# A change to a kernel

A Trainium2 kernel in raw Bass. Each change is traced through the code before it is run; then its result is given, and at the end why.

## The inputs

From the reference program:

~~~python
D_MODEL = 2048
BATCH = 1
SEQ = 256
DEPTH = 1
CHUNK = 64
NORM_EPS = 1e-6
RWKV_HEAD_DIM = 64
RWKV_HEADS = D_MODEL // RWKV_HEAD_DIM
RWKV_DECAY_LORA = 96
RWKV_AAA_LORA = 96
RWKV_GATE_LORA = 256
RWKV_GN_EPS = 64e-5
GDN_HEAD_DIM = 128
GDN_HEADS = D_MODEL // GDN_HEAD_DIM
GDN_CONV = 4
D_FF = -(-8 * D_MODEL // (3 * 256)) * 256
RWKV_SPLITS = (D_MODEL, D_MODEL, D_MODEL, RWKV_DECAY_LORA, RWKV_AAA_LORA, RWKV_GATE_LORA)
RWKV_COLS = sum(RWKV_SPLITS)
IN_SPLITS = (RWKV_COLS, 3 * D_MODEL, D_MODEL, GDN_HEADS, GDN_HEADS, D_MODEL, D_MODEL)
IN_COLS = sum(IN_SPLITS)
kernel_name = 'hybrid_rwkv7_gdn_sandwich_block'
_drawn_inputs = setup_inputs
def setup_inputs(seed: int = 0) -> dict:
    key = jax.random.key(seed)
    ks = jax.random.split(key, 26)
    L, D = DEPTH, D_MODEL
    nrm = lambda kk, shape, s: s * jax.random.normal(kk, shape, jnp.float32)
    gain = lambda kk, shape: 1.0 + nrm(kk, shape, 0.05)
    dt = jnp.exp(jax.random.uniform(ks[21], (L, GDN_HEADS), jnp.float32, math.log(1e-3), math.log(1e-1)))
    return {
        'x': nrm(ks[0], (BATCH, SEQ, D), 1.0),
        'norm_mix_pre': gain(ks[1], (L, D)),
        'norm_mix_post': gain(ks[2], (L, D)),
        'norm_ffn_pre': gain(ks[3], (L, D)),
        'norm_ffn_post': gain(ks[4], (L, D)),
        'w_in': nrm(ks[5], (L, D, IN_COLS), D ** -0.5),
        'rwkv_mix': jax.random.uniform(ks[6], (L, RWKV_COLS), jnp.float32),
        'rwkv_w0': jnp.linspace(-5.0, 1.0, D, dtype=jnp.float32)[None, :] + nrm(ks[7], (L, D), 0.1),
        'rwkv_w2': nrm(ks[8], (L, RWKV_DECAY_LORA, D), 0.1 * RWKV_DECAY_LORA ** -0.5),
        'rwkv_a0': nrm(ks[9], (L, D), 0.1),
        'rwkv_a2': nrm(ks[10], (L, RWKV_AAA_LORA, D), 0.1 * RWKV_AAA_LORA ** -0.5),
        'rwkv_g2': nrm(ks[11], (L, RWKV_GATE_LORA, D), RWKV_GATE_LORA ** -0.5),
        'rwkv_k_k': 0.85 + nrm(ks[12], (L, D), 0.05),
        'rwkv_k_a': gain(ks[13], (L, D)),
        'rwkv_r_k': nrm(ks[14], (L, RWKV_HEADS, RWKV_HEAD_DIM), 0.1),
        'rwkv_ln_w': gain(ks[15], (L, D)),
        'rwkv_ln_b': nrm(ks[16], (L, D), 0.02),
        'gdn_conv_w': nrm(ks[17], (L, GDN_CONV, 3 * D), GDN_CONV ** -0.5),
        'gdn_a_log': jnp.log(jax.random.uniform(ks[18], (L, GDN_HEADS), jnp.float32, 1.0, 16.0)),
        'gdn_dt_bias': dt + jnp.log(-jnp.expm1(-dt)),
        'gdn_norm_w': gain(ks[19], (L, GDN_HEAD_DIM)),
        'w_out': nrm(ks[20], (L, D, D), D ** -0.5),
        'ffn_w_gate': nrm(ks[22], (L, D, D_FF), D ** -0.5),
        'ffn_w_up': nrm(ks[23], (L, D, D_FF), D ** -0.5),
        'ffn_w_down': nrm(ks[24], (L, D_FF, D), D_FF ** -0.5),
    }
def setup_inputs(seed=0):
    import zlib
    import numpy as np
    out = dict(_drawn_inputs(seed))
    spreads = {}
    factors = {'rwkv_w2': 8.0, 'rwkv_k_k': 4.411, 'rwkv_ln_b': 5.102}
    for name, (base, spread) in spreads.items():
        noise = np.random.default_rng([zlib.crc32(name.encode()), seed]).standard_normal(out[name].shape)
        drawn = base * np.exp(spread * noise) if base else spread * noise
        out[name] = jnp.asarray(drawn.astype(out[name].dtype))
    for name, factor in factors.items():
        out[name] = (out[name] * factor).astype(out[name].dtype)
    return out
~~~

## The kernel

This version passes the check below. Parts that the changes do not touch are left out, as marked.

~~~python
from contextlib import ExitStack
import math
import numpy as np
import concourse.bass as bass
from concourse import mybir
F32 = mybir.dt.float32
F32R = mybir.dt.float32r
I32 = mybir.dt.int32
ALU = mybir.AluOpType
ACT = mybir.ActivationFunctionType
AX = mybir.AxisListType
P = 128
D = 2048
T = 256
NT = T // P
KC = D // P
NU = D // P
CH = 64
# ... lines 19 to 29 left out
NORM_EPS = 1e-6
GN_EPS = 64e-5
KAPPA = math.exp(-0.5)
PW = 384
QU = 24
QL = 16
LW = 480
OW = (344, 344, 344, 344, 336, 336)
OAT = (0, 344, 688, 1032, 1376, 1712)
OP = len(OW)
OG = 7
OQ = OG * OP
QALL = QL + QU * NU
QBUF = 4
# ... lines 44 to 47 left out
NORM1, NORM2 = 14, 15
OMM, OKA, HW0, HA0 = 22, 25, 26, 27
NPAR = 28
class Steps:
    def __init__(self, sem, names):
        self.sem, self.names, self.n, self.next = sem, list(names), len(names), 0
        assert len(set(names)) == len(names)
    def at(self, name):
        assert self.names[self.next] == name, (name, self.names[self.next])
        self.next = (self.next + 1) % self.n
        return 1
    def after(self, name, unit=0, lag=0):
        return unit * self.n + (self.names.index(name) + 1 - lag * self.n)
    def step(self, name, ins):
        ins.then_inc(self.sem, self.at(name))
def rsqrt_names(tag):
    return [f"{tag}{i}" for i in range(11)]
def rsqrt(nc, dve, done, tag, unit, y, v, t, lag=0):
    names = iter(rsqrt_names(tag))
    def step(ins):
        name = next(names)
        done.step(name, ins)
        dve.wait_ge(done.sem, done.after(name, unit, lag))
    step(nc.vector.tensor_scalar(y.bitcast(I32), v.bitcast(I32), -0.5, 1597463007.0, ALU.mult, ALU.add))
    step(nc.vector.tensor_scalar(v, v, -0.5, None, ALU.mult))
    for _ in range(3):
        step(nc.vector.tensor_tensor(t, y, y, ALU.mult))
        step(nc.vector.tensor_tensor(t, t, v, ALU.mult))
        step(nc.vector.scalar_tensor_tensor(y, t, 1.5, y, ALU.add, ALU.mult))
def build(nc, a, out):
    with ExitStack() as ctx:
        def sb(name, shape, dt=F32, c=ctx):
            return c.enter_context(nc.sbuf_tensor(name, shape, dt))
        def sem(name):
            return ctx.enter_context(nc.semaphore(name))
        ps = ctx.enter_context(nc.psum_tensor("ps", [P, 8, 512], F32))
        xh = sb("xh", [P, KC, T], F32R)
        xl = sb("xl", [P, KC, T], F32R)
        ident = sb("ident", [P, P])
        par = sb("par", [P, NPAR, NU])
        par2 = par[:].rearrange("p a b -> p (a b)")
        keep = sb("keep", [P, KC, T])
        mixT = keep
        stage = sb("stage", [P, 3 * 8 * PW])
        hi_all = sb("hi_all", [P, QBUF * 2 * PW], F32R)
        lo_all = sb("lo_all", [P, QBUF * 2 * PW], F32R)
        early = sb("early", [P, 3 * D])
# ... lines 95 to 100 stand in the diff
        rows_in = sem("rows_in")
        tiles = sem("tiles")
        x_in = [sem(f"x_in{i}") for i in range(2)]
        masks_made = sem("masks_made")
        hi_ready, lo_ready = sem("hi_ready"), sem("lo_ready")
        quantum_done, pass_out = sem("quantum_done"), sem("pass_out")
# ... lines 107 to 115 left out
        hi, lo = ([x[:, 2 * PW * i:2 * PW * (i + 1)].rearrange("p (k n) -> p k n", k=2) for i in range(QBUF)]
# ... lines 117 to 172 left out
        def product(o, kc, t, high, low):
            xs = slice(t * P, (t + 1) * P)
# ... lines 175 to 177 left out
        def project(pe, u, q):
# ... lines 179 to 181 left out
            pe.wait_ge(lo_ready, count(u, q + 1))
# ... lines 183 to 185 left out
            last.then_inc(quantum_done, 1)
        def project_lora(pe, q):
            pe.wait_ge(lo_ready, count(None, q + 1))
            for t in range(NT):
                last = product(ps[:, 4 + t, 0:LW], q, t, split_of(hi, None, q), split_of(lo, None, q))
            last.then_inc(quantum_done, 1)
        def take_out(act, u, j):
            act.wait_ge(quantum_done, count(u, 8 * (j + 1)))
            for t in range(NT):
                last = nc.scalar.activation(pu[:, t, (j % 3) * PW:(j % 3 + 1) * PW], ps[:, 6 + t, 0:PW], ACT.Copy)
            last.then_inc(pass_out, 1)
# ... lines 197 to 203 stand in the diff
        def out_pass(n):
            return n // OG if n < OQ else n - OQ
        def out_columns(n):
            p = out_pass(n)
            return slice(OAT[p], OAT[p] + OW[p])
# ... lines 209 to 219 left out
        def out_quantum(n):
# ... lines 221 to 225 left out
            at = c.start - (OAT[4] if n >= OQ + 4 else 0)
            return tile[:, :, at:at + c.stop - c.start]
        def load_out_weights(sp):
            for j in range(2 * OP + 2):
                sp.wait_ge(lo_ready, QALL + out_last(j - 3) + 1 if j >= 3 else 24 * (NU - 1) + (4 * (10 + j) - 8))
                to = out_raw(j)
                if j < 2 * OP:
                    k0, cs = 8 * (j % 2), slice(OAT[j // 2], OAT[j // 2] + OW[j // 2])
# ... lines 234 to 256 left out
        def out_pe(pe, n, bank, kc0, first):
            pe.wait_ge(lo_ready, QALL + n + 1)
            w = OW[out_pass(n)]
            for k in range(2):
                kc = kc0 + k
                for t in range(NT):
                    xs, o = slice(t * P, (t + 1) * P), ps[:, bank + t, 0:w]
# ... lines 264 to 281 left out
        def take_part(act, p):
            act.wait_ge(quantum_done, QALL + OG * (p + 1))
            b = part_bank(p)
            nc.scalar.activation(part[:, :, OAT[p]:OAT[p] + OW[p]], ps[:, b:b + NT, 0:OW[p]], ACT.Copy).then_inc(pass_out, 1)
        def mix_hi(act, g):
            act.wait_ge(quantum_done, count(NU - 1, 17 + g))
            nc.scalar.activation(xh[:, 2 * g:2 * g + 2, :], mixT[:, 2 * g:2 * g + 2, :], ACT.Copy).then_inc(mixed_hi, 1)
        def mix_lo(dve, g):
            dve.wait_ge(mixed_hi, g + 1)
            nc.vector.tensor_tensor(xl[:, 2 * g:2 * g + 2, :], mixT[:, 2 * g:2 * g + 2, :],
                                    xh[:, 2 * g:2 * g + 2, :].bitcast(F32), ALU.subtract).then_inc(mixed_lo, 1)
        def out_sum_dve(dve, p):
            dve.wait_ge(quantum_done, QALL + OQ + p + 1)
# ... lines 295 to 300 stand in the diff
                if p + t:
                    act.wait_ge(out_square, NT * p + t)
                nc.scalar.activation(junk_out[:, 0:OW[p]], part[:, t, OAT[p]:OAT[p] + OW[p]], ACT.Square,
                                     accum_out=ssy[:, t, p:p + 1]).then_inc(out_square, 1)
        G8 = range(KC // 2)
        pre_dve = Steps(sem("pre_dve"), ["par", "var0"] + rsqrt_names("rs0_") + ["xs0", "var1"] + rsqrt_names("rs1_") + ["xs1"]
                        + [f"lo{g}" for g in G8]
                        + ["omm", "oka", "hw0", "ha0", "lomm0", "lomm1", "lomm2", "lomm3", "gnw"]
                        + ["shift0", "shift1", "shift2", "shift3", "tlg", "beta", "y", "ymax", "yabs", "sp", "g"])
# ... lines 310 to 341 stand in the diff
        lnw = mb("lnw", [P, P])
        lnb = mb("lnb", [P, P])
        def load_lora(eng, u):
            eng.dma_start(w2s[:], a["rwkv_w2"][0][:, bass.ds(u * P, P)]).then_inc(lora_in, 16)
            eng.dma_start(a2s[:], a["rwkv_a2"][0][:, bass.ds(u * P, P)]).then_inc(lora_in, 16)
        def load_gate(eng, u):
            g2 = a["rwkv_g2"][0].rearrange("(k p) n -> p k n", p=P)
            eng.dma_start(g2s[:], g2[:, :, bass.ds(u * P, P)]).then_inc(gate_in, 16)
        def load_lnw(eng, u):
            eng.dma_start(lnw[:], a["rwkv_ln_w"][0][bass.ds(u * P, P)].partition_broadcast(P)).then_inc(lnw_in, 16)
        def load_lnb(eng, u):
            eng.dma_start(lnb[:], a["rwkv_ln_b"][0][bass.ds(u * P, P)].partition_broadcast(P)).then_inc(lnb_in, 16)
        N_SMALL = 7
        N_ROWS = 14
        with ExitStack() as c1:
            def tb(name, shape, dt=F32):
                return sb(name, shape, dt, c1)
            xt = tb("xt", [P, NT, D])
            junk = tb("junk", [P, D])
            prow = [tb(f"prow{i}", [P, P]) for i in range(3)]
            ss = tb("ss", [P, NT])
# ... lines 363 to 456 left out
                            act.wait_ge(A.sem, A.after("ss0"))
# ... lines 458 to 512 left out
                    def step(name, ins):
                        D_.step(name, ins)
                        dve.wait_ge(D_.sem, D_.after(name))
                    dve.wait_ge(Pe.sem, Pe.after("par"))
                    step("par", nc.vector.tensor_copy(par2[:, 0:352], ps[:, 7, 0:352]))
# ... lines 518 to 561 left out
                    step("sp", nc.vector.scalar_tensor_tensor(sp2[:], sp2[:], 0.0, sp1[:], ALU.max, ALU.add))
# ... lines 563 to 575 left out
                    pe.wait_ge(D_.sem, D_.after("xs1"))
# ... lines 577 to 591 left out
        with ExitStack() as c2:
            def tb(name, shape, dt=F32):
                return sb(name, shape, dt, c2)
# ... lines 595 to 601 left out
            rkv, qkv, sq = rows_of(0, 3), rows_of(3, 3), rows_of(6, 3)
# ... lines 603 to 614 left out
            wlast = tb("wlast", [P, T // CH])
# ... lines 616 to 630 stand in the diff
            yc = tb("yc", [P, 6, BK // 2])
# ... lines 632 to 673 left out
            E, A, V, G = (Steps(m, names) for m, names in zip(front_sem, (pe_names, act_names, dve_names, pool_names)))
# ... lines 675 to 689 left out
                def after(steps, name):
                    wait(pe, steps, name, u, lag)
# ... lines 692 to 758 left out
                def after(steps, name):
                    wait(pe, steps, name, u)
# ... lines 761 to 946 left out
            def mix_act(act, u, prev, more):
# ... lines 948 to 963 left out
                def after(steps, name):
                    wait(act, steps, name, u)
# ... lines 966 to 1062 left out
                for b, even in enumerate(QUADS[0::2]):
                    fn(f"xf{b}", xt_[even, :, QUADS[1]], ps[even, 2, T:T + 6 * BK].rearrange("p (a j) -> p a j", a=6),
                       scale=-1.0)
# ... lines 1066 to 1070 left out
            def finish_act(act, u):
# ... lines 1072 to 1081 left out
                squares_act(act, u, 0)
                fill(OQ + QBUF - n_at[0])
# ... lines 1084 to 1089 stand in the diff
            def ts_v(steps, name, o, x, s1, s2, op0, op1=ALU.bypass):
                if s2 is None:
# ... lines 1092 to 1094 left out
            def stv_v(steps, name, o, x, s, y, op0=ALU.mult, op1=ALU.add):
# ... lines 1096 to 1099 left out
                def after(steps, name):
                    wait(dve, steps, name, u, lag)
# ... lines 1102 to 1123 left out
                def after(steps, name):
                    wait(dve, steps, name, u, lag)
                def done(name):
                    after(VB, name)
# ... lines 1128 to 1184 left out
                def after(steps, name):
                    wait(dve, steps, name, u)
                def done(name):
                    after(V, name)
# ... lines 1189 to 1340 left out
            def finish_dve(dve, u):
# ... lines 1342 to 1353 left out
                fill(OQ + QBUF - n_at[0])
                turn_dve(dve, u, 0)
                fill(1)
                for p in range(OP):
# ... lines 1358 to 1363 stand in the diff
                wait(pool, VB, "r10", u, lag)
                tt_g(GB, "on", oo[:], oo[:], rs[:, 4:6].unsqueeze(2).to_broadcast([P, NT, P]))
                wait(pool, GB, "on", u, lag)
                tt_g(GB, "onw", oo[:], oo[:], gnw[:].unsqueeze(1).to_broadcast([P, NT, P]))
# ... lines 1368 to 1370 left out
                def after(steps, name):
                    wait(pool, steps, name, u)
# ... lines 1373 to 1405 left out
            with nc.Block() as block:
                @block.sync
                def _(sp):
                    for u in range(1, NU):
                        load_unit_weights(sp, u)
                    load_out_weights(sp)
                    wait(sp, V, "xi", NU - 1)
                    wait(sp, E, "g", NU - 1)
# ... lines 1414 to 1419 stand in the diff
                        nc.gpsimd.memset(tile[:], 0.0)
                    mix_pool(pool, 0, False)
                    for u in range(1, NU):
                        mix_pool(pool, u, True)
                    output_pool(pool, NU - 1, 0)
                @block.scalar
                def _(act):
                    mix_act(act, 0, False, True)
                    for u in range(1, NU - 1):
                        mix_act(act, u, True, True)
                    mix_act(act, NU - 1, True, False)
                    finish_act(act, NU - 1)
                @block.vector
                def _(dve):
                    mix_dve(dve, 0, False, True)
                    for u in range(1, NU - 1):
                        mix_dve(dve, u, True, True)
                    mix_dve(dve, NU - 1, True, False)
                    finish_dve(dve, NU - 1)
                @block.tensor
                def _(pe):
                    mix_pe(pe, 0, False, True)
                    for u in range(1, NU - 1):
                        mix_pe(pe, u, True, True)
# ... lines 1444 to 1580 stand in the diff
                load_down(0, 0, QD - 4)
                load_down(1, 1, QD)
# ... lines 1583 to 1673 stand in the diff
                        for t in range(NT):
                            c0 = (k % 2) * T + t * P
# ... lines 1676 to 1681 stand in the diff
                        if q == 0 and not first:
# ... lines 1683 to 1705 stand in the diff
def kernel(**inputs):
# ... lines 1707 to 1718 left out
~~~

## The check

Each version is built for the chip and then run in the instruction-level simulator with its race detector on. The run must end, and the outputs must be finite and agree with the reference within bounds. A version can fail by a data race, a semaphore race, a deadlock, NaN or inf, wrong values, a read of memory that it has not written, or a refusal by the build. The simulator fills memory that was never written with NaN and refuses most reads of bytes that still belong to an earlier tile.

## Change 1, to the kernel above

~~~diff
--- before.py
+++ after.py
@@ -95,6 +95,8 @@
         x1 = early[:, 0:2 * D].rearrange("p (t n) -> p t n", t=NT)
         row = early[:, 2 * D:3 * D]
         ssy = sb("ssy", [P, NT, OP])
+        late = sb("late", [P, 17 * T])
+        scaled = late[:, 0:2 * D].rearrange("p (t n) -> p t n", t=NT)
         part = keep[:].rearrange("p a b -> p (a b)").rearrange("p (t n) -> p t n", t=NT)
         weights_in = [sem(f"weights_in{i}") for i in range(3)]
         small_in = sem("small_in")
@@ -197,7 +199,7 @@
         def pass_columns(u, j):
             return 3 * u + (3 + j)
         mixed_hi, mixed_lo = sem("mixed_hi"), sem("mixed_lo")
-        out_sum, out_square = sem("out_sum"), sem("out_square")
+        out_sum, out_square, out_scaled = sem("out_sum"), sem("out_square"), sem("out_scaled")
         x1_in, row_in = sem("x1_in"), sem("row_in")
         w_out3 = a["w_out"][0].rearrange("(kc p) n -> p kc n", p=P)
         junk_out = mb("junk_out", [P, OW[0]])
@@ -295,6 +297,13 @@
             dve.wait_ge(pass_out, 3 * NU + 2 + p + 1)
             cs, b = slice(OAT[p], OAT[p] + OW[p]), last_bank(p)
             nc.vector.tensor_tensor(part[:, :, cs], part[:, :, cs], ps[:, b:b + NT, 0:OW[p]], ALU.add).then_inc(out_sum, 1)
+        def out_scale_dve(dve, p):
+            if p == 0:
+                dve.wait_ge(row_in, 16)
+            dve.wait_ge(out_sum, p + 1)
+            cs = slice(OAT[p], OAT[p] + OW[p])
+            nc.vector.tensor_tensor(scaled[:, :, cs], part[:, :, cs], row[:, cs].unsqueeze(1).to_broadcast([P, NT, OW[p]]),
+                                    ALU.mult).then_inc(out_scaled, 1)
         def out_square_act(act, p):
             act.wait_ge(out_sum, p + 1)
             for t in range(NT):
@@ -310,32 +319,67 @@
         pre_act = Steps(sem("pre_act"), ["ss0", "ss1"] + [f"hi{g}" for g in G8]
                         + ["un0", "un1", "un2", "un3", "tlw", "tla", "tlg", "beta", "alog", "exp", "ln"])
         pre_pe = Steps(sem("pre_pe"), ["par"] + [f"x{g}" for g in G8] + ["lora"])
-        def transpose_x_pe(pe, done, src, read_out, groups=G8):
+        def transpose_x_pe(pe, done, src, read_out, groups=G8, bank=0):
             for g in groups:
                 if g >= 4:
                     pe.wait_ge(read_out.sem, read_out.after(f"lo{g - 4}"))
                 for k in range(2):
                     for t in range(NT):
-                        last = nc.tensor.transpose(ps[:, g % 4, k * T + t * P:k * T + (t + 1) * P],
+                        last = nc.tensor.transpose(ps[:, bank + g % 4, k * T + t * P:k * T + (t + 1) * P],
                                                    src[:, t, (2 * g + k) * P:(2 * g + k + 1) * P], ident[:])
                 done.step(f"x{g}", last)
-        def transpose_x_act(act, done, turned, weight, groups=G8):
+        def transpose_x_act(act, done, turned, weight, groups=G8, bank=0):
             for g in groups:
                 act.wait_ge(turned.sem, turned.after(f"x{g}"))
                 for k in range(2):
                     kc = 2 * g + k
-                    last = nc.scalar.activation(xh[:, kc, :], ps[:, g % 4, k * T:(k + 1) * T], ACT.Copy,
+                    last = nc.scalar.activation(xh[:, kc, :], ps[:, bank + g % 4, k * T:(k + 1) * T], ACT.Copy,
                                                 scale=par[:, weight, kc:kc + 1])
                 done.step(f"hi{g}", last)
-        def transpose_x_dve(dve, done, high, weight, groups=G8):
+        def transpose_x_dve(dve, done, high, weight, groups=G8, bank=0):
             for g in groups:
                 dve.wait_ge(high.sem, high.after(f"hi{g}"))
                 for k in range(2):
                     kc = 2 * g + k
                     last = nc.vector.scalar_tensor_tensor(
-                        xl[:, kc, :], ps[:, g % 4, k * T:(k + 1) * T], par[:, weight, kc:kc + 1],
+                        xl[:, kc, :], ps[:, bank + g % 4, k * T:(k + 1) * T], par[:, weight, kc:kc + 1],
                         xh[:, kc, :].bitcast(F32), ALU.mult, ALU.subtract)
                 done.step(f"lo{g}", last)
+        CB = 512
+        NB = D // CB
+        wr = stage[:, 0:16 * CB].rearrange("p (s k n) -> p s k n", s=4, k=4)
+        whi, wlo = ([x[:, 2 * CB * i:2 * CB * (i + 1)].rearrange("p (k n) -> p k n", k=2) for i in range(3)]
+                    for x in (hi_all, lo_all))
+        x2 = part
+        ffn_landed = [sem(f"ffn_in{i}") for i in range(4)]
+        ffn_hi, ffn_lo, ffn_used = sem("ffn_hi"), sem("ffn_lo"), sem("ffn_used")
+        wg = a["ffn_w_gate"][0].rearrange("(kc p) n -> p kc n", p=P)
+        wu = a["ffn_w_up"][0].rearrange("(kc p) n -> p kc n", p=P)
+        def ffn_quantum(q):
+            return wr[:, (q // 2) % 4, 2 * (q % 2):2 * (q % 2) + 2, :]
+        def load_ffn(sp, jb, f):
+            kc = 4 * (f % 4)
+            sp.dma_start(wr[:, f % 4, :, :], (wg if f < 4 else wu)[:, kc:kc + 4, bass.ds(jb * CB, CB)]
+                         ).then_inc(ffn_landed[f % 4], 16)
+        def stage_hi(act, n, b, src):
+            if not (isinstance(n, int) and n < 2):
+                act.wait_ge(ffn_used, n - 1)
+            nc.scalar.activation(whi[b], src, ACT.Copy).then_inc(ffn_hi, 1)
+        def stage_lo(dve, n, b, src):
+            dve.wait_ge(ffn_hi, n + 1)
+            nc.vector.tensor_tensor(wlo[b], src, whi[b].bitcast(F32), ALU.subtract).then_inc(ffn_lo, 1)
+        def stage_mm(pe, n, b, left_hi, left_lo, o, first, tokens=range(NT)):
+            pe.wait_ge(ffn_lo, n + 1)
+            for k in range(2):
+                for t in tokens:
+                    xs = slice(t * P, (t + 1) * P)
+                    nc.tensor.matmul(o(t), left_hi[:, k, xs], whi[b][:, k, :], start=first and k == 0, stop=False,
+                                     skip_group_check=True)
+                    nc.tensor.matmul(o(t), left_hi[:, k, xs], wlo[b][:, k, :], start=False, stop=False,
+                                     skip_group_check=True)
+                    last = nc.tensor.matmul(o(t), left_lo[:, k, xs], whi[b][:, k, :], start=False, stop=False,
+                                            skip_group_check=True)
+            return last
         w2s = mb("w2s", [LORA_W, P])
         a2s = mb("a2s", [LORA_A, P])
         g2s = mb("g2s", [P, 2, P])
@@ -616,15 +660,15 @@
             glast = tb("glast", [P, T // CH])
             dd = tb("dd", [P, NT, P])
             sqo = tb("sqo", [P, 2, T])
-            dm = tb("dm", [P, NT, 2, CH])
-            vt = tb("vt", [P, NT, P])
-            vb = tb("vb", [P, NT, P])
-            kd = tb("kd", [P, NT, P])
-            bt = tb("bt", [P, 2, T // CH, CH])
-            tr = tb("tr", [P, 6, 2, CH])
-            sl = tb("sl", [P, T // CH, 2, 2, CH])
-            sv = tb("sv", [P, T // CH, 2, CH])
-            uv = tb("uv", [P, T // CH, 2, CH])
+            def late_rows(at, n):
+                return late[:, at * T:(at + n) * T]
+            dm = late_rows(0, 1).rearrange("p (t a j) -> p t a j", t=NT, a=2)
+            vt, vb, kd = (late_rows(1 + i, 1).rearrange("p (t n) -> p t n", t=NT) for i in range(3))
+            bt = late_rows(4, 2).rearrange("p (h c j) -> p h c j", h=2, c=T // CH)
+            tr = late_rows(6, 3).rearrange("p (c a j) -> p c a j", c=6, a=2)
+            sl = late_rows(9, 4).rearrange("p (c h a j) -> p c h a j", c=T // CH, h=2, a=2)
+            sv = late_rows(13, 2).rearrange("p (c h j) -> p c h j", c=T // CH, h=2)
+            uv = late_rows(15, 2).rearrange("p (c h j) -> p c h j", c=T // CH, h=2)
             xi = tb("xi", [P, 6, BK])
             xs = tb("xs", [P, 6, BK])
             xt_ = tb("xit", [P, 6, CH])
@@ -1084,6 +1128,10 @@
                 turn_act(act, u, 0)
                 fill(OQ + OP - n_at[0])
                 for p in range(OP):
+                    if p == OP - 1:
+                        act.wait_ge(ffn_landed[0], 16)
+                        act.wait_ge(quantum_done, QALL + OQ + 4)
+                        stage_hi(act, 0, 0, ffn_quantum(0))
                     out_square_act(act, p)
             def tt_v(steps, name, o, x, y, op=ALU.mult):
                 steps.step(name, nc.vector.tensor_tensor(o, x, y, op))
@@ -1358,6 +1406,8 @@
                     out_sum_dve(dve, p)
                     if p == 0:
                         fill(1)
+                    out_scale_dve(dve, p)
+                stage_lo(dve, 0, 0, ffn_quantum(0))
             def tt_g(steps, name, o, x, y, op=ALU.mult):
                 steps.step(name, nc.gpsimd.tensor_tensor(o, x, y, op))
             def output_pool(pool, u, lag):
@@ -1414,6 +1464,9 @@
                     wait(sp, A, "kd1", NU - 1)
                     sp.dma_start(x1, a["x"][0].rearrange("(t p) n -> p t n", p=P)).then_inc(x1_in, 16)
                     sp.dma_start(row, a["norm_mix_post"][0].partition_broadcast(P)).then_inc(row_in, 16)
+                    for f, split in enumerate((OQ, OQ + 4, OQ + 4, OQ + OP)):
+                        sp.wait_ge(lo_ready, QALL + split)
+                        load_ffn(sp, 0, f)
                 @block.gpsimd
                 def _(pool):
                     for tile in clear:
@@ -1444,137 +1497,53 @@
                     mix_pe(pe, NU - 1, True, False)
                     finish_pe(pe, NU - 1)
         mix_ctx.close()
-        CB = 512
-        NB = D // CB
-        wr = stage[:, 0:16 * CB].rearrange("p (s k n) -> p s k n", s=4, k=4)
-        whi, wlo = ([x[:, 2 * CB * i:2 * CB * (i + 1)].rearrange("p (k n) -> p k n", k=2) for i in range(2)]
-                    for x in (hi_all, lo_all))
         ssx = sb("ssx", [P, NT])
         rr = sb("rr", [P, NT])
         rtm = sb("rtm", [P, NT])
-        x2 = part
-        class Stream:
-            def __init__(self, tag):
-                self.landed = [sem(f"{tag}_in{i}") for i in range(4)]
-                self.hi, self.lo, self.used = sem(f"{tag}_hi"), sem(f"{tag}_lo"), sem(f"{tag}_used")
-        def stage_hi(act, s, n, src):
-            if not (isinstance(n, int) and n < 2):
-                act.wait_ge(s.used, n - 1)
-            nc.scalar.activation(whi[s.par], src, ACT.Copy).then_inc(s.hi, 1)
-            s.par ^= 1
-        def stage_lo(dve, s, n, src):
-            dve.wait_ge(s.hi, n + 1)
-            nc.vector.tensor_tensor(wlo[s.par], src, whi[s.par].bitcast(F32), ALU.subtract).then_inc(s.lo, 1)
-            s.par ^= 1
-        def stage_mm(pe, s, n, left_hi, left_lo, o, first, last):
-            pe.wait_ge(s.lo, n + 1)
-            for k in range(2):
-                for t in range(NT):
-                    xs = slice(t * P, (t + 1) * P)
-                    nc.tensor.matmul(o(t), left_hi[:, k, xs], whi[s.par][:, k, :], start=first and k == 0, stop=False,
-                                     skip_group_check=True)
-                    nc.tensor.matmul(o(t), left_hi[:, k, xs], wlo[s.par][:, k, :], start=False, stop=False,
-                                     skip_group_check=True)
-                    mm = nc.tensor.matmul(o(t), left_lo[:, k, xs], whi[s.par][:, k, :], start=False,
-                                          stop=last and k == 1, skip_group_check=True)
-            mm.then_inc(s.used, 1)
-            s.par ^= 1
-        post_act = [f"sq{i}" for i in range(2 * NB)]
-        post_dve = ["sum", "var"] + rsqrt_names("p") + ["n0", "n1", "a0", "a1"]
-        def post_norm_dve(dve, V, sums, src, y, base, dst):
-            def done(name):
-                dve.wait_ge(V.sem, V.after(name))
-            V.step("sum", nc.vector.tensor_reduce(ssx[:], sums, AX.X, ALU.add))
-            done("sum")
-            V.step("var", nc.vector.tensor_scalar(ssx[:], ssx[:], 1.0 / D, NORM_EPS, ALU.mult, ALU.add))
-            done("var")
-            rsqrt(nc, dve, V, "p", 0, rr[:], ssx[:], rtm[:])
-            for t in range(NT):
-                V.step(f"n{t}", nc.vector.scalar_tensor_tensor(
-                    y[:, t, :].rearrange("p (n c) -> p n c", c=CB), src(t), rr[:, t:t + 1],
-                    row.rearrange("p (n c) -> p n c", c=CB), ALU.mult, ALU.mult))
-            for t in range(NT):
-                done(f"n{t}")
-                V.step(f"a{t}", nc.vector.tensor_tensor(dst[:, t, :], y[:, t, :], base[:, t, :], ALU.add))
-        with ExitStack() as c3:
-            y1 = sb("y1", [P, NT, D], F32, c3)
-            junk = sb("junk3", [P, D], F32, c3)
-            A = Steps(sem("out_act"), ["ss0", "ss1", "xs0", "xs1"] + [f"hi{g}" for g in G8])
-            V = Steps(sem("out_dve"), post_dve + ["v2"] + rsqrt_names("q") + [f"lo{g}" for g in G8])
-            E = Steps(sem("out_pe"), [f"x{g}" for g in G8])
-            with nc.Block() as block:
-                @block.scalar
-                def _(act):
-                    for t in range(NT):
-                        act.wait_ge(V.sem, V.after(f"a{t}"))
-                        if t:
-                            act.wait_ge(A.sem, A.after("ss0"))
-                        A.step(f"ss{t}", nc.scalar.activation(junk[:], x2[:, t, :], ACT.Square,
-                                                              accum_out=ssx[:, t:t + 1]))
-                    act.wait_ge(V.sem, V.after("q10"))
-                    for t in range(NT):
-                        A.step(f"xs{t}", nc.scalar.activation(y1[:, t, :], x2[:, t, :], ACT.Copy,
-                                                              scale=rr[:, t:t + 1]))
-                    transpose_x_act(act, A, E, NORM2)
-                @block.vector
-                def _(dve):
-                    dve.wait_ge(x1_in, 16)
-                    dve.wait_ge(row_in, 16)
-                    post_norm_dve(dve, V, ssy[:], lambda t: part[:, t, :].rearrange("p (n c) -> p n c", c=CB),
-                                  y1[:], x1, x2)
-                    dve.wait_ge(A.sem, A.after("ss1"))
-                    V.step("v2", nc.vector.tensor_scalar(ssx[:], ssx[:], 1.0 / D, NORM_EPS, ALU.mult, ALU.add))
-                    dve.wait_ge(V.sem, V.after("v2"))
-                    rsqrt(nc, dve, V, "q", 0, rr[:], ssx[:], rtm[:])
-                    transpose_x_dve(dve, V, A, NORM2)
-                @block.tensor
-                def _(pe):
-                    pe.wait_ge(A.sem, A.after("xs1"))
-                    transpose_x_pe(pe, E, y1, V)
+        half_rs = sb("half_rs", [P, NT])
+        gate_rs = sb("gate_rs", [P, NT])
         hidT = sb("hidT", [P, FKC, T])
         hh = [sb(f"hh{i}", [P, 2, T], F32R) for i in range(2)]
         hl = [sb(f"hl{i}", [P, 2, T], F32R) for i in range(2)]
-        tg_ = sb("ffn_tanh", [P, NT, CB])
-        gg = sb("ffn_gate", [P, NT, CB])
-        hid = sb("ffn_hidden", [P, NT, CB])
+        tg_, gg, hid = (late[:, NT * CB * i:NT * CB * (i + 1)].rearrange("p (t n) -> p t n", t=NT) for i in range(3))
+        whi.append(xh[:, 0:4, :].rearrange("p (k a) n -> p k (a n)", k=2))
+        wlo.append(xl[:, 0:4, :].rearrange("p (k a) n -> p k (a n)", k=2))
         y2 = x1
-        sq4 = sb("sq4", [P, NT, NB])
-        S = Stream("ffn")
+        sink = hidT[:, 0:8, :].rearrange("p (b a) c -> p b (a c)", b=NB)
         row2_in, result_out = sem("row2_in"), sem("result_out")
         tanh_done, gate_done, hidden_done = sem("tanh_done"), sem("gate_done"), sem("hidden_done")
         turned, stored = sem("turned"), sem("stored")
         down_in = [sem(f"down_in{i}") for i in range(2)]
         left_hi, left_lo = sem("left_hi"), sem("left_lo")
-        A = Steps(sem("ffn_act"), post_act)
-        V = Steps(sem("ffn_dve"), post_dve)
-        wg = a["ffn_w_gate"][0].rearrange("(kc p) n -> p kc n", p=P)
-        wu = a["ffn_w_up"][0].rearrange("(kc p) n -> p kc n", p=P)
+        down_sum, down_square = sem("down_sum"), sem("down_square")
+        A = Steps(sem("ffn_act"), [f"hi{g}" for g in G8] + ["ss0", "ss1"])
+        V = Steps(sem("ffn_dve"), ["sum", "var"] + rsqrt_names("p") + ["x0", "x1"]
+                  + [n for g in G8 for n in ([f"lo{g}", f"x{g + 2}"] if g < 6 else [f"lo{g}"])]
+                  + ["v2"] + rsqrt_names("q") + ["half", "gate"]
+                  + [n for t in range(NT) for n in [f"w{t}", f"var{t}"] + rsqrt_names(f"r{t}_") + [f"y{t}0", f"y{t}1"]])
+        E = Steps(sem("ffn_pe"), [f"x{g}" for g in G8])
         wd = a["ffn_w_down"][0].rearrange("(j k p) n -> j p k n", k=2, p=P)
         QF = 2 * (KC // 2)
         QD = QF * FB
         JD = FKC // 2
-        def quantum(q):
-            return wr[:, (q // 2) % 4, 2 * (q % 2):2 * (q % 2) + 2, :]
+        QE = QD + NB * (JD - 1)
         def down_quantum(s, b):
             return wr[:, 2 * s:2 * s + 2, :, :].rearrange("p k a c -> p k (a c)")[:, :, b * CB:(b + 1) * CB]
+        def tokens(t):
+            return ps[:].rearrange("p (n t) c -> p n t c", t=NT)[:, :, t, :]
         with nc.Block() as block:
             @block.sync
             def _(sp):
-                def load(jb, f, first):
-                    if not (first and f < 4):
-                        sp.wait_ge(S.lo, jb * QF + 2 * f - 6)
-                    w = wg if f < 4 else wu
-                    kc = 4 * (f % 4)
-                    sp.dma_start(wr[:, f % 4, :, :], w[:, kc:kc + 4, bass.ds(jb * CB, CB)]
-                                 ).then_inc(S.landed[f % 4], 16)
-                for f in range(8):
-                    load(0, f, True)
+                for f in range(4, 8):
+                    sp.wait_ge(ffn_lo, 2 * f - 6)
+                    load_ffn(sp, 0, f)
                 sp.dma_start(row, a["norm_ffn_post"][0].partition_broadcast(P)).then_inc(row2_in, 16)
                 with sp.Fori(1, FB) as jb:
                     for f in range(8):
-                        load(jb, f, False)
+                        sp.wait_ge(ffn_lo, jb * QF + 2 * f - 6)
+                        load_ffn(sp, jb, f)
                 def load_down(j, s, split):
-                    sp.wait_ge(S.lo, split)
+                    sp.wait_ge(ffn_lo, split)
                     src = wd[j] if isinstance(j, int) else wd[bass.ds(j, 1)].rearrange("o p k n -> p (o k) n")
                     sp.dma_start(wr[:, 2 * s:2 * s + 2, :, :].rearrange("p k a c -> p k (a c)"), src
                                  ).then_inc(down_in[s], 16)
@@ -1583,91 +1552,177 @@
                 with sp.Fori(1, JD // 2) as jj:
                     for s in range(2):
                         load_down(jj * 2 + s, s, jj * (2 * NB) + (QD + (s + 1) * NB - 2 * NB))
-                sp.wait_ge(V.sem, V.after("a1"))
-                sp.dma_start(out[0].rearrange("(t p) n -> p t n", p=P), y2).then_inc(result_out, 16)
-                sp.wait_ge(result_out, 16)
+                for t in range(NT):
+                    for h in range(2):
+                        sp.wait_ge(V.sem, V.after(f"y{t}{h}"))
+                        cs = slice(h * D // 2, (h + 1) * D // 2)
+                        sp.dma_start(out[0][t * P:(t + 1) * P, cs], y2[:, t, cs]).then_inc(result_out, 16)
+                sp.wait_ge(result_out, 64)
             @block.scalar
             def _(act):
-                S.par = 0
                 def store(jb):
                     act.wait_ge(turned, jb + 1)
                     nc.scalar.activation(hidT[:, bass.ds(jb * 4, 4), :],
                                          ps[:, 4:6, :].rearrange("p a (k c) -> p (a k) c", c=T), ACT.Copy
                                          ).then_inc(stored, 1)
+                def high(g):
+                    transpose_x_act(act, A, E, NORM2, range(g, g + 1), 4)
                 def block_act(jb, first):
                     for q in range(QF):
-                        if q % 2 == 0:
-                            act.wait_ge(S.landed[(q // 2) % 4], jb * 32 + 16 * (q // 8 + 1))
-                        stage_hi(act, S, jb * QF + q, quantum(q))
+                        if not (first and q == 0):
+                            if q % 2 == 0:
+                                act.wait_ge(ffn_landed[(q // 2) % 4], jb * 32 + 16 * (q // 8 + 1))
+                            stage_hi(act, jb * QF + q, q % 2, ffn_quantum(q))
+                        if first and q == 1:
+                            high(0)
+                            high(1)
+                        if first and 1 <= q <= 6:
+                            high(q + 1)
+                        if first and q == 8:
+                            for t in range(NT):
+                                act.wait_ge(V.sem, V.after("x7"))
+                                if t:
+                                    act.wait_ge(A.sem, A.after("ss0"))
+                                A.step(f"ss{t}", nc.scalar.activation(scaled[:, 0, :], x2[:, t, :], ACT.Square,
+                                                                      accum_out=ssx[:, t:t + 1]))
                         if q == 3 and not first:
                             store(jb - 1)
                         if q == 9:
-                            act.wait_ge(S.used, jb * QF + QF // 2)
-                            nc.scalar.activation(tg_[:], ps[:, 0:2, :], ACT.Tanh, scale=0.5).then_inc(tanh_done, 1)
+                            act.wait_ge(ffn_used, jb * QF + QF // 2)
+                            if first:
+                                act.wait_ge(V.sem, V.after("half"))
+                            for t in range(NT):
+                                last = nc.scalar.activation(tg_[:, t, :], ps[:, t, :], ACT.Tanh, scale=half_rs[:, t:t + 1])
+                            last.then_inc(tanh_done, 1)
                 block_act(0, True)
                 with act.Fori(1, FB) as jb:
                     block_act(jb, False)
                 store(FB - 1)
                 def down_act(j, s, n, landed):
-                    if not isinstance(j, int):
-                        act.wait_ge(S.used, n - NB)
+                    if not isinstance(j, int) or j >= 2:
+                        act.wait_ge(ffn_used, n - NB)
                     nc.scalar.activation(hh[s][:], hidT[:, bass.ds(j * 2, 2), :], ACT.Copy).then_inc(left_hi, 1)
                     act.wait_ge(down_in[s], landed)
                     for b in range(NB):
-                        stage_hi(act, S, n + b, down_quantum(s, b))
+                        stage_hi(act, n + b, b % 2, down_quantum(s, b))
                 act.wait_ge(stored, FB)
                 for s in range(2):
                     down_act(s, s, QD + NB * s, 16)
-                with act.Fori(1, JD // 2) as jj:
+                with act.Fori(1, JD // 2 - 1) as jj:
                     for s in range(2):
                         down_act(jj * 2 + s, s, jj * (2 * NB) + (QD + NB * s), jj * 16 + 16)
-                act.wait_ge(S.used, QD + NB * JD)
+                down_act(JD - 2, 0, QE - NB, 8 * JD)
+                act.wait_ge(ffn_used, QE - NB)
+                nc.scalar.activation(hh[1][:], hidT[:, 2 * JD - 2:2 * JD, :], ACT.Copy).then_inc(left_hi, 1)
+                act.wait_ge(down_in[1], 8 * JD)
+                for b in (2, 3, 0, 1):
+                    if b < 2:
+                        act.wait_ge(ffn_used, QE - 1 + b)
+                    nc.scalar.activation(whi[b], down_quantum(1, b), ACT.Copy).then_inc(ffn_hi, 1)
                 for t in range(NT):
-                    for b in range(NB):
-                        if t + b:
-                            act.wait_ge(A.sem, A.after(f"sq{t * NB + b - 1}"))
-                        A.step(f"sq{t * NB + b}", nc.scalar.activation(tg_[:, 0, :], ps[:, 2 * b + t, :], ACT.Square,
-                                                                       accum_out=sq4[:, t, b:b + 1]))
+                    act.wait_ge(down_sum, t + 1)
+                    if t:
+                        act.wait_ge(down_square, t)
+                    nc.scalar.activation(sink, tokens(t), ACT.Square, accum_out=ssx[:, t:t + 1]).then_inc(down_square, 1)
             @block.vector
             def _(dve):
-                S.par = 0
+                def done(name):
+                    dve.wait_ge(V.sem, V.after(name))
+                def new_x(g):
+                    cs = slice(2 * P * g, 2 * P * (g + 1))
+                    for t in range(NT):
+                        last = nc.vector.scalar_tensor_tensor(x2[:, t, cs], scaled[:, t, cs], rr[:, t:t + 1], x1[:, t, cs],
+                                                              ALU.mult, ALU.add)
+                    V.step(f"x{g}", last)
+                def low(g):
+                    transpose_x_dve(dve, V, A, NORM2, range(g, g + 1), 4)
                 def hidden(jb):
-                    dve.wait_ge(S.used, jb * QF + QF)
-                    nc.vector.scalar_tensor_tensor(hid[:], gg[:], 0.5, ps[:, 2:4, :], ALU.mult, ALU.mult
-                                                   ).then_inc(hidden_done, 1)
+                    dve.wait_ge(ffn_used, jb * QF + QF)
+                    for t in range(NT):
+                        last = nc.vector.scalar_tensor_tensor(hid[:, t, :], gg[:, t, :], gate_rs[:, t:t + 1], ps[:, 2 + t, :],
+                                                              ALU.mult, ALU.mult)
+                    last.then_inc(hidden_done, 1)
+                def second_norm():
+                    dve.wait_ge(A.sem, A.after("ss1"))
+                    V.step("v2", nc.vector.tensor_scalar(ssx[:], ssx[:], 1.0 / D, NORM_EPS, ALU.mult, ALU.add))
+                    done("v2")
+                    rsqrt(nc, dve, V, "q", 0, rr[:], ssx[:], rtm[:])
+                    V.step("half", nc.vector.tensor_scalar(half_rs[:], rr[:], 0.5, None, ALU.mult))
+                    done("half")
+                    V.step("gate", nc.vector.tensor_tensor(gate_rs[:], half_rs[:], rr[:], ALU.mult))
+                    done("gate")
                 def block_dve(jb, first):
                     for q in range(QF):
-                        stage_lo(dve, S, jb * QF + q, quantum(q))
+                        if not (first and q == 0):
+                            stage_lo(dve, jb * QF + q, q % 2, ffn_quantum(q))
+                        if first and q == 1:
+                            low(1)
+                            new_x(3)
+                        if first and 2 <= q <= 7:
+                            low(q)
+                            if q < 6:
+                                new_x(q + 2)
+                        if first and q == 8:
+                            second_norm()
                         if q == 1 and not first:
                             dve.wait_ge(gate_done, jb)
                             hidden(jb - 1)
                         if q == 9:
                             dve.wait_ge(tanh_done, jb + 1)
-                            nc.vector.scalar_tensor_tensor(gg[:], tg_[:], 1.0, ps[:, 0:2, :], ALU.add, ALU.mult
+                            nc.vector.scalar_tensor_tensor(gg, tg_, 1.0, ps[:, 0:2, :], ALU.add, ALU.mult
                                                            ).then_inc(gate_done, 1)
+                V.step("sum", nc.vector.tensor_reduce(ssx[:], ssy[:], AX.X, ALU.add))
+                done("sum")
+                V.step("var", nc.vector.tensor_scalar(ssx[:], ssx[:], 1.0 / D, NORM_EPS, ALU.mult, ALU.add))
+                done("var")
+                rsqrt(nc, dve, V, "p", 0, rr[:], ssx[:], rtm[:])
+                dve.wait_ge(x1_in, 16)
+                new_x(0)
+                new_x(1)
+                low(0)
+                new_x(2)
                 block_dve(0, True)
                 with dve.Fori(1, FB) as jb:
                     block_dve(jb, False)
                 dve.wait_ge(gate_done, FB)
                 hidden(FB - 1)
-                def down_dve(j, s, n):
+                def left(j, s):
                     dve.wait_ge(left_hi, j + 1)
                     nc.vector.tensor_tensor(hl[s][:], hidT[:, bass.ds(j * 2, 2), :], hh[s][:].bitcast(F32),
                                             ALU.subtract).then_inc(left_lo, 1)
+                def down_dve(j, s, n):
+                    left(j, s)
                     for b in range(NB):
-                        stage_lo(dve, S, n + b, down_quantum(s, b))
+                        stage_lo(dve, n + b, b % 2, down_quantum(s, b))
                 for s in range(2):
                     down_dve(s, s, QD + NB * s)
-                with dve.Fori(1, JD // 2) as jj:
+                with dve.Fori(1, JD // 2 - 1) as jj:
                     for s in range(2):
                         down_dve(jj * 2 + s, s, jj * (2 * NB) + (QD + NB * s))
+                down_dve(JD - 2, 0, QE - NB)
+                left(JD - 1, 1)
+                for i, b in enumerate((2, 3, 0, 1)):
+                    stage_lo(dve, QE + i, b, down_quantum(1, b))
                 dve.wait_ge(row2_in, 16)
-                dve.wait_ge(A.sem, A.after(f"sq{2 * NB - 1}"))
-                post_norm_dve(dve, V, sq4[:], lambda t: ps[:].rearrange("p (n t) c -> p n t c", t=NT)[:, :, t, :],
-                              y2, x2, y2)
+                def weighted(t):
+                    dve.wait_ge(down_sum, t + 1)
+                    V.step(f"w{t}", nc.vector.tensor_tensor(
+                        y2[:, t, :].rearrange("p (n c) -> p n c", c=CB), tokens(t),
+                        row.rearrange("p (n c) -> p n c", c=CB), ALU.mult))
+                for t in range(NT):
+                    one = slice(t, t + 1)
+                    weighted(t)
+                    dve.wait_ge(down_square, t + 1)
+                    V.step(f"var{t}", nc.vector.tensor_scalar(ssx[:, one], ssx[:, one], 1.0 / D, NORM_EPS, ALU.mult, ALU.add))
+                    done(f"var{t}")
+                    rsqrt(nc, dve, V, f"r{t}_", 0, rr[:, one], ssx[:, one], rtm[:, one])
+                    done(f"w{t}")
+                    for h in range(2):
+                        cs = slice(h * D // 2, (h + 1) * D // 2)
+                        V.step(f"y{t}{h}", nc.vector.scalar_tensor_tensor(y2[:, t, cs], y2[:, t, cs], rr[:, one], x2[:, t, cs],
+                                                                         ALU.mult, ALU.add))
             @block.tensor
             def _(pe):
-                S.par = 0
                 def turn(jb):
                     pe.wait_ge(hidden_done, jb + 1)
                     for k in range(4):
@@ -1676,6 +1731,9 @@
                             last = nc.tensor.transpose(ps[:, 4 + k // 2, c0:c0 + P], hid[:, t, k * P:(k + 1) * P],
                                                        ident[:])
                     last.then_inc(turned, 1)
+                def turn_x(g):
+                    pe.wait_ge(V.sem, V.after(f"x{g}"))
+                    transpose_x_pe(pe, E, x2, V, range(g, g + 1), 4)
                 def block_pe(jb, first):
                     for q in range(QF):
                         g = q // (QF // 2)
@@ -1683,23 +1741,34 @@
                             pe.wait_ge(gate_done, jb)
                         if q == 2 and not first:
                             turn(jb - 1)
+                        if first and q < 8:
+                            for x in (range(3) if q == 0 else range(q + 2, min(q + 3, 8))):
+                                turn_x(x)
+                            pe.wait_ge(V.sem, V.after(f"lo{q}"))
                         kc = 2 * (q % (QF // 2))
-                        stage_mm(pe, S, jb * QF + q, xh[:, kc:kc + 2, :], xl[:, kc:kc + 2, :],
-                                 lambda t: ps[:, 2 * g + t, :], kc == 0, kc == KC - 2)
+                        stage_mm(pe, jb * QF + q, q % 2, xh[:, kc:kc + 2, :], xl[:, kc:kc + 2, :],
+                                 lambda t: ps[:, 2 * g + t, :], kc == 0).then_inc(ffn_used, 1)
                 block_pe(0, True)
                 with pe.Fori(1, FB) as jb:
                     block_pe(jb, False)
                 turn(FB - 1)
                 pe.wait_ge(stored, FB)
-                def down_pe(j, s, n, first, last):
+                def down_pe(j, s, n, first):
                     pe.wait_ge(left_lo, j + 1)
                     for b in range(NB):
-                        stage_mm(pe, S, n + b, hh[s][:], hl[s][:], lambda t: ps[:, 2 * b + t, :], first, last)
+                        stage_mm(pe, n + b, b % 2, hh[s][:], hl[s][:], lambda t: ps[:, 2 * b + t, :], first
+                                 ).then_inc(ffn_used, 1)
                 for s in range(2):
-                    down_pe(s, s, QD + NB * s, s == 0, False)
-                with pe.Fori(1, JD // 2) as jj:
+                    down_pe(s, s, QD + NB * s, s == 0)
+                with pe.Fori(1, JD // 2 - 1) as jj:
                     for s in range(2):
-                        down_pe(jj * 2 + s, s, jj * (2 * NB) + (QD + NB * s), False, False)
+                        down_pe(jj * 2 + s, s, jj * (2 * NB) + (QD + NB * s), False)
+                down_pe(JD - 2, 0, QE - NB, False)
+                pe.wait_ge(left_lo, JD)
+                for t in range(NT):
+                    for i, b in enumerate((2, 3, 0, 1)):
+                        last = stage_mm(pe, QE + i, b, hh[1][:], hl[1][:], lambda t_: ps[:, 2 * b + t_, :], False, (t,))
+                    last.then_inc(down_sum, 1)
 _INS = ["x", "norm_mix_pre", "norm_mix_post", "norm_ffn_pre", "norm_ffn_post", "w_in", "rwkv_mix", "rwkv_w0",
         "rwkv_w2", "rwkv_a0", "rwkv_a2", "rwkv_g2", "rwkv_k_k", "rwkv_k_a", "rwkv_r_k", "rwkv_ln_w", "rwkv_ln_b",
         "gdn_conv_w", "gdn_a_log", "gdn_dt_bias", "gdn_norm_w", "w_out", "ffn_w_gate", "ffn_w_up", "ffn_w_down"]
~~~

### Trace

1. Hunks in order.
   - `late` (17·T floats) and its view `scaled`.
   - Semaphore `out_scaled`.
   - `out_scale_dve`: DVE, reads `part` and `row`, writes `scaled`.
   - `transpose_x_*` gain `bank`. The FFN staging helpers, `wr`, `whi`/`wlo` (three buffers) and the ffn semaphores move up.
   - dm…uv become views of `late`.
   - `finish_act`/`finish_dve` stage FFN quantum 0 early.
   - SP loads four FFN slots early.
   - The post-norm block is removed. Its norm goes into FFN block 0, with transposes in banks 4–7, `half_rs` and `gate_rs`.
   - The last down tile runs per token, with `whi[3]`/`wlo[3]` in `xh`/`xl`. The final norm and the store are split.

2. Does `late` hold all the views? dm 1, vt/vb/kd 3, bt 2, tr 3, sl 4, sv 2, uv 2 make 17 rows of 256. The old shapes give the same 4352 floats, so the c2 total is unchanged.
   FFN phase, in bytes: xh, xl, keep 49152; ident and par 2304; stage 36864; hi and lo 24576; early 24576; ssy 48; late 17408; hidT (FKC=44) 45056; hh and hl 8192; five small tiles 40. The sum is 208216 against about 212,800. Persistent tensors in left-out lines 107–115 cannot be counted, nor can the c1 total. Nothing printed overflows.

3. Does `scaled` overwrite last-unit data that is still read? `out_scale_dve(0)` follows `wait_ge(out_sum, 1)`, and `out_sum` waits `quantum_done ≥ QALL+OQ+1`. That PE work comes after the unit's own matmuls and consumes unit 15's mixed output, which passes through Pool's `onw`. The inner Pool lines are left out; the printed chain orders them. `row_in` is waited, and the `row` DMA precedes the new SP waits, so no cycle arises there.

4. Do the early loads land on live out weights? SP's start condition `24 * (NU - 1) + (4 * (10 + j) - 8)` fits a ring of three 3072-float slots, with out load j in slot (j+1)%3. `out_raw` itself is left out. Load 12 (passes 0–3) then sits at 3072, load 13 at 6144 and load 11 at 0. FFN slot 0 covers 0–2047 and waits `QALL+OQ`; slots 1 and 2 cover 2048–6143 and wait OQ+4; slot 3 covers 6144–8191 and waits OQ+OP. Each wait matches the slot's last reader.

5. Early `stage_hi(act, 0, 0, …)` writes hi_all 0–1023, which is split buffers 0 and 1 (768 each). QALL=400 and OQ=42, so n=42..47 use buffers 2,3,0,1,2,3, if `split_of` cycles by four. The wait `QALL + OQ + 4` covers n=45, the last user of buffer 1. `stage_lo` waits `ffn_hi ≥ 1`. ACT's wait for `ffn_landed[0]` depends on DVE fills through OQ, and those precede DVE's sums. No cycle.

6. `out_scaled` has no waiter. The next Block's DVE reads `scaled`, and the earlier `sum` likewise read `ssy`, made by ACT, with no wait on `out_square`. DVE wrote `scaled` itself, and after its last `out_scale_dve` it executed `stage_lo`, which waits on ACT. The Block end, where all engine programs finish, separates the two; its code is not printed.

7. FFN block 0, by hand. DVE runs x0, x1, lo0, x2, then at q=1 `stage_lo(1)`, lo1, x3, and at q=2 lo2, x4, up to q=5 lo5, x7, then lo6, lo7. The V list gives x0, x1, lo0, x2, lo1, x3, …, lo5, x7, lo6, lo7, the same order.
   PE at q=0 turns 0, 1, 2, waits lo0, multiplies, and `ffn_used` is 1. ACT at q=1 stages n=1, then hi0, hi1, hi2. Since lo0 needs hi0, and hi0 needs only E x0, there is no cycle.
   Middle trip q=4: ACT `stage_hi(4)` needs used 3 (PE q=2). DVE lo4 needs hi4 (ACT q=3), which needs E x4 (PE q=2). PE turns x6 after DVE q=4. At q=6 ACT makes hi7 from E x7 (PE q=5). It progresses.

8. Banks in that block. Transpose g=4 reuses bank 4 after `lo0`, which follows hi0. Matmuls use banks 0–3. Later `turn` writes banks 4 and 5, after PE has waited lo7. No collision.

9. Norm values. ACT squares at q=8 after x7, so `scaled[:, 0, :]` is free. `second_norm` waits ss1, and the tanh waits `half`. tanh(0.5·rr·g), then (tanh+1)·g, then times 0.5·rr²·up gives the SiLU gate times up with normalised inputs. `tg_`, `gg` and `hid` in `late` are written after all `scaled` reads. `gate` is waited before `hidden`. `rr` is rewritten only after x7.

10. Loads. f=4 waits `ffn_lo ≥ 2`, so quanta 0 and 1 are staged and slot 0 is reusable; its second landing gives 32, and q=8 waits 16·2=32. In block jb=1, f=0 waits 16−6=10, meaning quanta 8 and 9 are staged. `row` is reloaded after the early Block's readers.

11. Down loop. Trips jj=1..9 cover j=2..19. At j=20 n=QE−4 and landed is 8·22=176, the eleventh load. For j=21, `hh[1]` waits used QE−4, the end of j=19. Buffers 2 and 3 are unused by the down loop, and `xh`/`xl` readers are past. b=0 waits QE−1, and its last user was n=QE−2; b=1 waits QE, and its last user was QE−1. `left_lo` reaches 22. PE order 2,3,0,1 matches ACT and DVE. Every `stop` is now False; the old down calls were already so before their banks were read.

12. Final norm. `sink` is [P,4,512], as is `tokens(t)`. It lies on hidT chunks 0–7, long consumed. `weighted(t)` on DVE and the Square on ACT both wait `down_sum ≥ t+1` and read the same banks (0,2,4,6 for t=0), unordered. The Trainium skill's PSUM page says that simultaneous reads by two engines on one bank and quadrant collide on hardware. They are two reads with no write between them, so no data hazard exists; whether the detector counts them is not shown. PE meanwhile writes only the odd banks for t=1.

13. The rest of the tail. `ssx` columns are disjoint per token, and accum_out overwrites, as its earlier reuse shows. `w{t}` is waited before `y`. The V names are unique and in code order. Four stores give 64, as waited. Each DVE instruction has at most one PSUM tensor.

14. Weighing. The only open fault is the ACT/DVE read pair of step 12, a bank conflict if reads count. Space in unseen lines is a lesser risk. The riskiest new write, `scaled` over `late`, closes on `dve.wait_ge(out_sum, p + 1)`. A pass is forecast, with a bank conflict as the main alternative.

Verdict before the run: it passes the check (chance of passing: 66 in 100).

### Result

The version failed with a data race.

~~~text
PsumBankConflict: PSUM bank conflict (core 0): Activation READ(ps) and the earlier DVE READ(ps) both use PSUM bank 0, partitions 0-31, and nothing orders them: the earlier instruction is DVE instruction #2831 and engine Activation is only synchronized with DVE instructions through #2830.
Prior Instruction I-23107 : DVE TensorTensor wait:S[down_sum]>=1 out=[dt.float32@early_set:[[6144, 128], [1, 2048]]] in=[dt.float32@ps_set:[[4096, 128], [1024, 4], [1, 512]], dt.float32@early_set+4096:[[6144, 128], [1, 2048]]] op=AluOpType.mult  update:S[ffn_dve]++1
Current Instruction I-22773 : ACT Activation wait:S[down_sum]>=1 out=[dt.float32@hidT_set:[[11264, 128], [1, 2048]], dt.float32@ssx_set:[[2, 128], [1, 1]]] in=[dt.float32@ps_set:[[4096, 128], [1024, 4], [1, 512]], 0, 1, 0] func=ActivationFunctionType.Square  update:S[down_square]++1
~~~

## Trying a fix

Step 12 names this fault: for t=0, DVE #2831 in `weighted` and ACT's Square, both behind `S[down_sum]>=1`, read PSUM bank 0 unordered. A repair must order the readers; DVE waiting on `down_square` first leaves ACT free to square token 1 early.

~~~diff
--- before.py
+++ after.py
@@ -1707,4 +1707,5 @@
                 def weighted(t):
                     dve.wait_ge(down_sum, t + 1)
+                    dve.wait_ge(down_square, t + 1)
                     V.step(f"w{t}", nc.vector.tensor_tensor(
                         y2[:, t, :].rearrange("p (n c) -> p n c", c=CB), tokens(t),
@@ -1713,5 +1714,4 @@
                     one = slice(t, t + 1)
                     weighted(t)
-                    dve.wait_ge(down_square, t + 1)
                     V.step(f"var{t}", nc.vector.tensor_scalar(ssx[:, one], ssx[:, one], 1.0 / D, NORM_EPS, ALU.mult, ALU.add))
                     done(f"var{t}")
~~~

ACT's Square needs only `down_sum` and its own `down_square`, so DVE's earlier wait closes no cycle. It orders the product after the Square on the same banks and still guards `ssx` before `var{t}`. Token 1's Square and PE's writes use the odd banks while token 0 uses the even ones. No count or space changes. The remaining risk is a fault in the tail that this one hid. Chance of passing: 85 in 100.

The patched version passed the check.

The pass confirms that the Square and the product of a token, once ordered, satisfy the check, and that no further fault appears in the tail; the patched version was not run on a chip. It cures the fault by order and changes no value. It gives up the overlap of both readers within a token, also where they would be on different banks. ACT waiting for `w{t}` before its Square would be another place.

## Why change 1 failed

The deciding rule is on the Trainium skill's PSUM page: two engines on one bank and quadrant at once collide, reads against reads included. Before the change, DVE waited for ACT's last square, `sq{2 * NB - 1}`, ahead of `post_norm_dve`, so its reads of PSUM came after all of ACT's.

A run on a chip would be harmed where the two reads overlap in time: the page reports `PSUM_COLLISION`, status 1004, with colliding reads mostly returning wrong data.

The trace in hindsight. Step 12 found the pair and then let it go. It quoted the hardware rule and added "no data hazard exists; whether the detector counts them is not shown". The page it cited says reads against reads raise the error, so the step held enough to call the pair a fault. Step 14 then ranked an unordered pair, which no wait keeps apart, below a pass.

The printed diff also showed the earlier style: it removes `dve.wait_ge(A.sem, A.after(f"sq{2 * NB - 1}"))`. Step 1 did not list that removed wait, and step 12 did not compare it. The patched version restores the same order, ACT first and then DVE, token by token.

Step 11's claim that "the old down calls were already so" is sound for `stop`: every old down call passed `last` as False.

To carry over. When a change lets two engines reach the same PSUM bank and quadrant, as ACT and DVE do here from one semaphore value, look for waits that order the two even if both only read, and check whether a removed wait used to order them.
